# A change to a kernel

A Trainium2 kernel in raw Bass. Each change is traced through the code before it is run; then its result is given, and at the end why.

## The inputs

From the reference program:

~~~python
D_MODEL = 1024
BATCH = 1
SEQ = 512
DEPTH = 2
N_MIXERS = 2
N_RET_LAYERS = (DEPTH + 1) // 2
N_GDN_LAYERS = DEPTH // 2
RET_HEADS = 4
RET_QK_DIM = D_MODEL // RET_HEADS
RET_V_DIM = 2 * D_MODEL // RET_HEADS
RET_QK_W = RET_HEADS * RET_QK_DIM
RET_V_W = RET_HEADS * RET_V_DIM
RET_IN_W = 2 * RET_QK_W + 2 * RET_V_W
RET_CHUNK = 128
ROPE_BASE = 10000.0
GDN_HEADS = 8
GDN_K_DIM = D_MODEL // GDN_HEADS
GDN_V_DIM = D_MODEL // GDN_HEADS
GDN_QK_W = GDN_HEADS * GDN_K_DIM
GDN_V_W = GDN_HEADS * GDN_V_DIM
GDN_CONV_CH = 2 * GDN_QK_W + GDN_V_W
GDN_IN_W = GDN_CONV_CH + GDN_V_W + 2 * GDN_HEADS
GDN_CHUNK = 64
CONV_WIDTH = 4
D_FF = 4 * D_MODEL
EPS = 1e-6
kernel_name = "hybrid_retention_gated_deltanet_trunk"
_drawn_inputs = setup_inputs
def setup_inputs(seed: int = 0) -> dict:
    key = jax.random.key(seed)
    ks = jax.random.split(key, 16)
    nr, nd = N_RET_LAYERS, N_GDN_LAYERS
    nrm = jax.random.normal
    x = nrm(ks[0], (BATCH, SEQ, D_MODEL), jnp.float32)
    norm_gains = 1.0 + 0.02 * nrm(ks[1], (DEPTH, 4, D_MODEL), jnp.float32)
    ret_w_in = nrm(ks[2], (nr, D_MODEL, RET_IN_W), jnp.float32) * D_MODEL ** -0.5
    ret_gn_gain = 1.0 + 0.02 * nrm(ks[3], (nr, RET_V_W), jnp.float32)
    ret_w_out = nrm(ks[4], (nr, RET_V_W, D_MODEL), jnp.float32) * RET_V_W ** -0.5
    gdn_w_in = nrm(ks[5], (nd, D_MODEL, GDN_IN_W), jnp.float32) * D_MODEL ** -0.5
    gdn_conv_w = nrm(ks[6], (nd, CONV_WIDTH, GDN_CONV_CH), jnp.float32) * CONV_WIDTH ** -0.5
    gdn_a_log = jnp.log(jax.random.uniform(ks[7], (nd, GDN_HEADS), jnp.float32, 1.0, 16.0))
    dt = jnp.exp(jax.random.uniform(ks[8], (nd, GDN_HEADS), jnp.float32,
                                    float(np.log(1e-3)), float(np.log(1e-1))))
    gdn_dt_bias = dt + jnp.log(-jnp.expm1(-dt))
    gdn_norm_gain = 1.0 + 0.02 * nrm(ks[9], (nd, GDN_V_DIM), jnp.float32)
    gdn_w_out = nrm(ks[10], (nd, GDN_V_W, D_MODEL), jnp.float32) * GDN_V_W ** -0.5
    mlp_w_up = nrm(ks[11], (DEPTH, D_MODEL, D_FF), jnp.float32) * D_MODEL ** -0.5
    mlp_w_down = nrm(ks[12], (DEPTH, D_FF, D_MODEL), jnp.float32) * D_FF ** -0.5
    return {"x": x, "norm_gains": norm_gains,
            "ret_w_in": ret_w_in, "ret_gn_gain": ret_gn_gain, "ret_w_out": ret_w_out,
            "gdn_w_in": gdn_w_in, "gdn_conv_w": gdn_conv_w, "gdn_a_log": gdn_a_log,
            "gdn_dt_bias": gdn_dt_bias, "gdn_norm_gain": gdn_norm_gain, "gdn_w_out": gdn_w_out,
            "mlp_w_up": mlp_w_up, "mlp_w_down": mlp_w_down}
def setup_inputs(seed=0):
    import zlib
    import numpy as np
    out = dict(_drawn_inputs(seed))
    spreads = {}
    factors = {}
    for name, (base, spread) in spreads.items():
        noise = np.random.default_rng([zlib.crc32(name.encode()), seed]).standard_normal(out[name].shape)
        drawn = base * np.exp(spread * noise) if base else spread * noise
        out[name] = __import__('jax').numpy.asarray(drawn.astype(out[name].dtype))
    for name, factor in factors.items():
        out[name] = (out[name] * factor).astype(out[name].dtype)
    return out
~~~

## The kernel

This version passes the check below. Parts that the changes do not touch are left out, as marked.

~~~python
from contextlib import ExitStack
import numpy as np
import concourse.bass as bass
from concourse import mybir
F32 = mybir.dt.float32
F32R = mybir.dt.float32r
U8 = mybir.dt.uint8
BF16 = mybir.dt.bfloat16
ALU = mybir.AluOpType
ACT = mybir.ActivationFunctionType
AX = mybir.AxisListType
P = 128
D = 1024
T = 512
KT = D // P
TT = T // P
# ... lines 17 to 26 left out
GC = 512
# ... lines 28 to 55 left out
def hybrid_trunk(nc, x, norm_gains, ret_w_in, ret_gn_gain, ret_w_out, gdn_w_in, gdn_conv_w, gdn_a_log,
# ... lines 57 to 66 left out
    resid = plan.tile("resid", [P, TT, D], F32)
# ... lines 68 to 70 left out
    w_raw = plan.tile("w_raw", [P, 2, CK, GC], F32)
    w_hi = plan.tile("w_hi", [P, 2, CK, GC], F32R)
    w_lo = plan.tile("w_lo", [P, 2, CK, GC], F32R)
    gains_at = plan.place(8 * KB)
    gains = plan.tile("gains", [P, 2, D], F32, gains_at)
    SS_MIX, ROOT_MIX, SS_RES, ROOT_RES, NEWTON, RSTD_MIX, RSTD_RES, EPS_COL, SS_HALF, HALF_EPS = \
        0, 1, 2, 3, 4, 7, 8, 9, 10, 11
    eps = stat[:, EPS_COL, 0:1]
    big_at = plan.place(0)
    def big(name, shape, dtype, kb):
        made = plan.tile(name, shape, dtype, big_at + int(kb * KB))
        size = int(np.prod(shape[1:])) * {U8: 1, BF16: 2}.get(dtype, 4)
        assert big_at + int(kb * KB) + size <= nc.sbuf_usable_end
        return made
    normed = big("normed", [P, 2, D], F32, 64)
    mix = big("mix", [P, TT, D], F32, 80)
    warm = big("warm", [P, P + T], BF16, 0)
    raw_side = [big(f"raw_side{n}", [P, CK, GC], F32, 80 + 8 * n) for n in range(2)]
    RAW = [w_raw[:, 0, :, :], w_raw[:, 1, :, :]] + [t[:, :, :] for t in raw_side]
    qk_t = big("qk_t", [P, 2 * KT, T], F32, 0)
    v_tm = big("v_tm", [P, TT, 2 * D], F32, 32)
    gate = big("gate", [P, TT, 2 * D], F32, 64)
    rope_tmp = big("rope_tmp", [P, 4, T], F32, 64)
    rope = big("rope", [P, 2, T], F32, 72)
    score = plan.tile("score", [P, 2, TT, T], F32, act_at)
    decay = plan.tile("decay", [P, RH, T], F32, act_at + 16 * KB)
    bn = plan.tile("bn", [P, RH * TT, 16], F32, act_at + 24 * KB)
    centred = plan.tile("centred", [P, 3, RV], F32, act_at + 26 * KB)
    BN_MEAN, BN_VAR, BN_ROOT, BN_NEWTON, BN_RSTD = 6, 7, 8, 9, 12
    y_hi = big("y_hi", [P, VT, T], F32R, 0)
    y_lo = big("y_lo", [P, VT, T], F32R, 32)
    hid_hi = big("hid_hi", [P, HALF_TILES, T], F32R, 0)
    hid_lo = big("hid_lo", [P, HALF_TILES, T], F32R, 32)
    relu = big("relu", [P, 4, T], F32, 64)
    side_hi = [big(f"side_hi{n}", [P, CK, GC], F32R, 8 * n) for n in range(4)]
    side_lo = [big(f"side_lo{n}", [P, CK, GC], F32R, 32 + 8 * n) for n in range(4)]
# ... lines 107 to 112 stand in the diff
    gv = big("gv", [P, GH, T], F32, 16)
    gq = big("gq", [P, GH, T], F32, 32)
    gz = big("gz", [P, 2, TT, GC], F32, 48)
    neg_l_t = big("neg_l_t", [P, UNITS, P], F32, 64)
    k_tok = [plan.tile("k_tok0", [P, UNITS // 2, P], F32, gains_at), big("k_tok1", [P, UNITS // 2, P], F32, 64)]
    x_in = big("x_in", [P, GH, P], F32, 72)
    o_in = big("o_in", [P, GH, P], F32, 76)
    block_l = big("block_l", [P, BLOCK, BLOCK], F32, 56)
    block_tmp = big("block_tmp", [P, BLOCK, BLOCK], F32, 60)
    attn = big("attn", [P, UNITS, P], F32, 80)
    go_hi = big("go_hi", [P, KT, T], F32R, 0)
    go_lo = big("go_lo", [P, KT, T], F32R, 32)
    ba_hi = big("ba_hi", [P, KT, P], F32R, 32)
    ba_lo = big("ba_lo", [P, KT, P], F32R, 36)
    ba_t = big("ba_t", [P, T], F32, 56)
    ba_cols = big("ba_cols", [P, TT, 2 * GH], F32, 58)
    conv_rows = big("conv_rows", [CONV * 3 * KT, P], F32, 59)
    ba_raw = big("ba_raw", [P, KT, 2 * GH], F32, 96.25)
    col = big("col", [P, 13, UNITS], F32, 96.25)
    (BETA, G, NEG_GCUM, EXP_G, EXP_TOT, EXP_REST, SS_K, SS_Q, R_K, N_K, R_Q, S_U, S_V) = range(13)
    EXP_G_Q = SS_Q
    z_gain = big("z_gain", [P, P], F32, 97.875)
    conv_w = big("conv_w", [P, CONV, 3 * KT], F32, 98.875)
    head_rows = big("head_rows", [P, 4, GH], F32, 99.25)
    g_rows = big("g_rows", [UNITS, P], F32, 62)
    g_spread = nc.dram_tensor("g_spread", (UNITS, P), F32, kind="Internal").ap()
    ct = plan.tile("ct", [P, 16, UNITS], F32, dump_at)
    inv_t = plan.tile("inv_t", [P, UNITS, P], F32, act_at)
    upright = plan.tile("upright", [P, UNITS, BLOCK], F32, act_at + 16 * KB)
    half_prod = plan.tile("half_prod", [P, UNITS, BLOCK], F32, act_at + 20 * KB)
    pair = [plan.tile(f"pair{n}", [P, UNITS // 2, 2 * BLOCK], F32, act_at + (24 + 4 * n) * KB) for n in range(2)]
    states = [plan.tile(f"state{n}", [P, GH, P], F32, act_at + (16 + 12 * n) * KB) for n in range(2)]
    o_sq = plan.tile("o_sq", [P, GH, P], F32, act_at + 20 * KB)
    v_new = plan.tile("v_new", [P, GH, P], F32, act_at + 24 * KB)
# ... lines 147 to 168 left out
    with ExitStack() as ctx:
        bank = [ctx.enter_context(nc.psum_tensor(f"bank{n}", [P, T], F32)) for n in range(8)]
        sems = {}
        def sem(name):
            if name not in sems:
                sems[name] = ctx.enter_context(nc.semaphore(name))
            return sems[name]
# ... lines 176 to 209 left out
        def _(sp):
            def stream(start, groups, w, chunks, col0=0):
# ... lines 212 to 218 left out
                if c0 == 0:
                    sp.dma_start(resid[:, 0, :], x[0, 0:P, :]).then_inc(sem("x_landed0"), 16)
                    sp.dma_start(gains[:, 1, :], norm_gains[0, 0, :].partition_broadcast(P))\
                        .then_inc(sem("gains_landed"), 16)
                    load(0, 0, slice(col0, col0 + GC))
                    load(0, 1, slice(col0, col0 + GC))
                    for m in (2, 3):
                        sp.dma_start(resid[:, m, :], x[0, m * P:(m + 1) * P, :]).then_inc(sem(f"x_landed{m}"), 16)
                    for j in range(2):
                        sp.dma_start(raw_side[j][:, :, :], rows[:, j * CK:(j + 1) * CK, GC:2 * GC])\
                            .then_inc(sem(f"side_landed{j}"), 16)
                    sp.wait_ge(sem("dve_low"), 1)
                with sp.Fori(0 if c0 else 2, groups) as g:
                    cols = bass.ds(sp.snap(g * GC + col0), GC)
# ... lines 233 to 236 left out
                    stream(up, 4, mlp_w_up[layer], 2, half * FF // 2)
                    stream(down, 2, mlp_w_down[layer, half * FF // 2:(half + 1) * FF // 2, :], 4)
            stream(RET_QK, 12, ret_w_in[0], 2)
            stream(RET_OUT, 2, ret_w_out[0], 4)
            sp.dma_start(ba_raw[:, :, :], gdn_w_in[0].rearrange("(k p) n -> p k n", p=P)[:, :, 4 * D:GDN_IN])\
                .then_inc(sem("ba_landed"), 16)
            stream_mlp(0)
            for start, first in ((GDN_K, D), (GDN_V, 2 * D), (GDN_Q, 0), (GDN_Z, 3 * D)):
                stream(start, 2, gdn_w_in[0], 2, first)
            stream(GDN_OUT, 2, gdn_w_out[0], 2)
            stream_mlp(1)
            for m in range(TT):
                sp.wait_ge(sem("residual_low"), m + 1)
                sp.dma_start(out[0, m * P:(m + 1) * P, 0:GC], resid[:, m, 0:GC]).then_inc(sem("stored"), 16)
                sp.wait_ge(sem("residual_done"), 3 * TT + m + 1)
                sp.dma_start(out[0, m * P:(m + 1) * P, GC:D], resid[:, m, GC:D]).then_inc(sem("stored"), 16)
            sp.wait_ge(sem("stored"), 16 * 2 * TT)
        @block.gpsimd
        def _(pool):
            def low_part(raw, before, slot, pieces=1):
                for half in range(2):
                    pool.wait_ge(w_high, before + (half + 1))
                    for n in range(pieces):
                        k = half * CK // 2 + n
                        kt = slice(k, k + CK // 2 // pieces)
                        done = nc.gpsimd.tensor_tensor(LO[slot][:, kt, :], RAW[raw][:, kt, :],
                                                       HI[slot][:, kt, :].bitcast(F32), ALU.subtract)
                    done.then_inc(w_ready, 1)
            def low_parts(first, last):
                with pool.Fori(first // 2, last // 2) as i:
                    for s in range(2):
                        low_part(s, i * 4 + 2 * s, s)
            def low_side(c, slot, pieces=1):
                low_part(c if c < 4 else c % 2, 2 * c, slot, pieces)
# ... lines 271 to 277 stand in the diff
                    pool.wait_ge(sem("acts_transposed"), TT * (b - 1) + m + 3)
                    pool.wait_ge(sem("gains_landed"), GAINS_LANDED[b])
                    share = normed[:, m, GC:2 * GC]
                    nc.gpsimd.tensor_tensor(share, resid[:, m, GC:2 * GC], gains[:, 1, GC:2 * GC], ALU.mult)\
                        .then_inc(sem("share_gained"), 1)
            pool.memset(warm[:, :], 0.0).then_inc(sem("warm_cleared"), 1)
            low_side(0, 0)
            pool.wait_ge(w_high, 4)
            second = slice(CK // 2, CK)
            nc.gpsimd.tensor_tensor(LO[1][:, second, :], RAW[1][:, second, :], HI[1][:, second, :].bitcast(F32),
                                    ALU.subtract).then_inc(w_ready, 2)
            for j in (2, 3):
                low_side(j, HEAD_SLOTS[0][j])
            low_parts(4, RET_OUT[1] + 2)
            for n in range(RH * TT):
                h, m = n // TT, n % TT
                pool.wait_ge(sem("y_centred"), n + 1)
                y = gate[:, m, h * RV:(h + 1) * RV]
                nc.gpsimd.tensor_tensor(y, y, centred[:, n % 3, :], ALU.mult).then_inc(sem("y_gated"), 1)
            low_parts(RET_OUT[1] + 2, FIRST_CHUNK[1] - 2)
            low_side(FIRST_CHUNK[1] - 2, TAIL_SLOTS[2])
            low_side(FIRST_CHUNK[1] - 1, TAIL_SLOTS[3])
            norm_share(1)
            low_head(1)
            low_parts(FIRST_CHUNK[1] + 4, FIRST_CHUNK[2] - 2)
            low_side(FIRST_CHUNK[2] - 2, TAIL_SLOTS[2])
            low_side(FIRST_CHUNK[2] - 1, TAIL_SLOTS[3])
            norm_share(2)
            low_side(GDN_K[1], 0)
            low_side(GDN_K[1] + 1, 1)
            pool.wait_ge(bank_full, 4 * GDN_K[0])
            pool.memset(ba_hi[:, :, :].bitcast(F32), 0.0)
            pool.memset(ba_lo[:, :, :].bitcast(F32), 0.0).then_inc(sem("ba_cleared"), 1)
            low_side(GDN_K[1] + 2, HEAD_SLOTS[2][2])
            low_side(GDN_K[1] + 3, HEAD_SLOTS[2][3])
            low_parts(GDN_K[1] + 4, GDN_Q[1])
            def bound(h):
                pool.wait_ge(sem("tri_exped"), h + 1)
                units = attn[:, h * TT:(h + 1) * TT, :]
                nc.gpsimd.affine_select(units, units, [[0, TT], [1, P]], ALU.is_ge, 0.0, base=0, channel_multiplier=-1)                    .then_inc(sem("decay_made"), 1)
            for n in range(4):
                bound(2 * n)
                bound(2 * n + 1)
                low_side(GDN_Q[1] + n, n % 2)
            for c in range(GDN_Z[1], GDN_OUT[1]):
                low_side(c, c % 2, 2)
            pool.wait_ge(chunk_used, GDN_Z[2] + 2)
            pool.memset(inv_t[:, batch_units(0), :], 0.0).then_inc(sem("inv_t_cleared"), 1)
            pool.wait_ge(bank_full, 4 * GDN_OUT[0])
            pool.memset(inv_t[:, batch_units(1), :], 0.0).then_inc(sem("inv_t_cleared"), 1)
            pool.wait_ge(sem("inv_t_cleared"), 2)
            pool.wait_ge(sem("blocks_flipped"), 2)
            for batch in range(2):
                pool.memset(pair[batch][QUARTERS[0], :, BLOCK:2 * BLOCK], 0.0).then_inc(sem("pair_seeded"), 1)
                pool.wait_ge(sem("pair_seeded"), 3 * batch + 1)
                for i in range(2):
                    nc.gpsimd.tensor_copy(pair[batch][QUARTERS[i], :, small_cells(i)],
                                          upright[QUARTERS[i], batch_units(batch), :]).then_inc(sem("pair_seeded"), 1)
                pool.wait_ge(sem("pair_seeded"), 3 * batch + 3)
            for q in QUARTERS:
                nc.gpsimd.tensor_copy(inv_t[q, batch_units(1), q], flipped[q, batch_units(1), :])\
                    .then_inc(sem("late_seeded"), 1)
            pool.wait_ge(sem("late_seeded"), 4)
            low_part(0, 2 * GDN_OUT[1], 0)
            pool.wait_ge(emptied, 4 * GDN_OUT[0])
            for p in range(2):
                for m in range(TT):
                    z = gz[:, p, m, :].rearrange("p (h e) -> p h e", h=4)
                    nc.gpsimd.tensor_tensor(z, z, z_gain[:, :].rearrange("p (o e) -> p o e", o=1)
                                            .broadcast_to([P, 4, P]), ALU.mult).then_inc(sem("z_gained"), 1)
# ... lines 348 to 361 left out
            norm_share(3)
# ... lines 363 to 367 left out
        def _(pe):
            def three(dst, sta_hi, sta_lo, mov_hi, mov_lo, first, last):
                pe.matmul(dst, sta_hi, mov_hi, start=first, stop=False)
                pe.matmul(dst, sta_hi, mov_lo, start=False, stop=False)
                return pe.matmul(dst, sta_lo, mov_hi, start=False, stop=last)
            def part(c, j, parity, chunks, m, features_out, a_hi, a_lo, tokens=slice(0, T), fresh=False, slot=None,
                     halfway=None):
                hi, lo = HI[j % 2 if slot is None else slot], LO[j % 2 if slot is None else slot]
                mm = slice(m * P, (m + 1) * P)
                dst = bank[4 * parity + m][:, tokens] if features_out else bank[4 * parity + m][:, :]
                for kt in range(CK):
                    if fresh and kt % (CK // 2) == 0:
                        pe.wait_ge(w_ready, c * 2 + (2 * j + 1 + kt // (CK // 2)))
                    if halfway and kt == CK // 2:
                        halfway()
                    k = j * CK + kt
                    ends = (k == 0, k == chunks * CK - 1)
                    if features_out:
                        done = three(dst, hi[:, kt, mm], lo[:, kt, mm], a_hi[:, k, tokens], a_lo[:, k, tokens], *ends)
                    else:
                        done = three(dst, a_hi[:, k, mm], a_lo[:, k, mm], hi[:, kt, :], lo[:, kt, :], *ends)
                return done
            def group(c, parity, chunks, features_out, a_hi, a_lo, aside={}, tiles=None, ahead=None):
                for j in range(chunks):
                    if tiles is not None:
                        pe.wait_ge(tiles[0], tiles[1] + CK * (j + 1))
                    for m in range(4):
                        if ahead and j == 0:
                            ahead(m)
                        done = part(c, j, parity, chunks, m, features_out, a_hi, a_lo, fresh=m == 0)
                        if j == chunks - 1:
                            done.then_inc(bank_full, 1)
                        elif m == 3:
                            done.then_inc(chunk_used, 1)
                        if (j, m) in aside:
                            aside[j, m]()
# ... lines 404 to 413 stand in the diff
                    done = pe.transpose(turned(m, k), normed[:, m % 2, k * P:(k + 1) * P], ident)
                done.then_inc(sem("acts_transposed"), 1)
            def last_group(norm, start, a_hi, a_lo):
                g0, c0, _ = start
                c = c0 + 2
                pe.wait_ge(emptied, 4 * g0)
                for m, j in ((0, 0), (1, 0), (0, 1), (1, 1), (2, 0), (3, 0), (2, 1), (3, 1)):
                    if (m, j) == (3, 1):
                        turn_tile(norm, 0)
                    done = part(c, j, 1, 2, m, False, a_hi, a_lo, fresh=m == 0,
                                halfway=(lambda: turn_tile(norm, 1)) if (m, j) == (3, 1) else None)
                    if j:
                        done.then_inc(bank_full, 1)
                    elif m == 3:
                        done.then_inc(chunk_used, 1)
            def tail(norm, start, a_hi, a_lo):
                g0, c0, _ = start
                c = c0 + 4
                def one(m, j):
                    done = part(c, j, 1, 4, m, False, a_hi, a_lo, fresh=m == 0, slot=TAIL_SLOTS[j])
                    if j == 3:
                        done.then_inc(bank_full, 1)
                    elif m == 3:
                        done.then_inc(chunk_used, 1)
                pe.wait_ge(emptied, 4 * g0)
                for m in range(4):
                    one(m, 0)
                for j in range(1, 4):
                    one(0, j)
                    one(1, j)
                if norm == 4:
                    for m in (2, 3):
                        for j in range(1, 4):
# ... lines 447 to 882 left out
        def _(act):
# ... lines 884 to 912 left out
            def load_gains(b):
                for n, row in enumerate(GAIN_ROWS[b]):
                    if row is not None:
                        act.dma_start(gains[:, n, :], norm_gains[row[0], row[1], :].partition_broadcast(P))\
                            .then_inc(sem("gains_landed"), 16)
            def root(m, ss, to, bias, done):
                act.activation(stat[:, to, m:m + 1], stat[:, ss, m:m + 1], ACT.Sqrt, scale=1.0 / D, bias=bias)\
                    .then_inc(sem(done), 1)
            def sum_squares(src, m, where):
                chain.link(act.activation(dump[:, 0:src.shape[-1]], src, ACT.Square, accum_out=stat[:, where, m:m + 1]))
            def tail_splits(start):
                g0, c0, u0 = start
                act.wait_ge(chunk_used, u0 + 3 + 1)
                split_one(c0 + 4 + 2, TAIL_SLOTS[2])
                split_one(c0 + 4 + 3, TAIL_SLOTS[3])
            def half_squares(b):
                for m in range(TT):
                    act.wait_ge(emptied, 4 * (NEXT_GROUP[b] - 2) + m + 1)
                    act.activation(dump[:, 0:GC], mix[:, m, 0:GC], ACT.Square, accum_out=stat[:, SS_HALF, m:m + 1])\
                        .then_inc(sem("half_squared"), 1)
                    act.wait_ge(sem("half_squared"), TT * (b - 1) + m + 1)
            def mix_root(b, m):
                if b == 0:
                    return
                if b % 2:
                    act.wait_ge(bank_full, 4 * (NEXT_GROUP[b] - 1) + m + 1)
                    act.activation(dump[:, 0:GC], bank[4 + m][:, :], ACT.Square, accum_out=stat[:, SS_MIX, m:m + 1])\
                        .then_inc(sem("bank_squared"), 1)
                    act.wait_ge(sem("bank_squared"), TT * (b // 2) + m + 1)
                else:
                    act.wait_ge(emptied, 4 * (NEXT_GROUP[b] - 1) + m + 1)
                    sum_squares(mix[:, m, GC:2 * GC], m, SS_MIX)
                act.wait_ge(sem("half_eps_made"), TT * b)
                root(m, SS_MIX, ROOT_MIX, stat[:, HALF_EPS, m:m + 1], "mix_rooted")
            def resid_root(b, m):
                if b:
                    act.wait_ge(sem("residual_done"), TT * (b - 1) + m + 1)
                else:
                    act.wait_ge(sem(f"x_landed{m}"), 16)
# ... lines 952 to 960 stand in the diff
                act.wait_ge(sem("acts_transposed"), TT * b + m + 1)
                for first, n, src in turned_pieces(m):
                    done = act.activation(act_hi[:, first:first + n, m * P:(m + 1) * P], src, ACT.Copy)
                    if (first + n) % 4 == 0:
                        done.then_inc(sem("act_high"), 1)
            def head_splits(b, first, last):
                c = FIRST_CHUNK[b]
                for j in range(first, last):
                    split_one(c + j, HEAD_SLOTS[b][j])
            def third_split(start):
                g0, c0, u0 = start
                act.wait_ge(chunk_used, u0 + 1)
                split_one(c0 + 4, 0)
            def norms_of_last_mlp(ready):
                c, slots = FIRST_CHUNK[3], HEAD_SLOTS[3]
                mix_root(3, 0)
                mix_root(3, 1)
                resid_root(3, 0)
                act.wait_ge(chunk_used, ready)
                split_half(c, slots[0], 0)
                resid_root(3, 1)
                norm_share(3, 0)
                norm_share(3, 1)
                high_acts(3, 0)
                split_half(c, slots[0], 1)
                high_acts(3, 1)
                mix_root(3, 2)
                act.wait_ge(bank_full, 4 * NEXT_GROUP[3])
                head_splits(3, 1, 2)
# ... lines 990 to 995 stand in the diff
                high_acts(3, 3)
            def norms(b, ready):
                if b == 3:
                    norms_of_last_mlp(ready)
                    return
                mix_root(b, 0)
                mix_root(b, 1)
                resid_root(b, 0)
                if b:
                    norm_share(b, 0)
                resid_root(b, 1)
                if b:
                    norm_share(b, 1)
                    act.wait_ge(chunk_used, ready)
                if b:
                    head_splits(b, 0, 1)
                    high_acts(b, 0)
                    high_acts(b, 1)
                else:
                    act.wait_ge(w_landed[0], 16)
                    for m in range(2):
                        high_acts(0, m)
                        kt = slice(m * CK // 2, (m + 1) * CK // 2)
                        act.activation(HI[0][:, kt, :], w_raw[:, 0, kt, :], ACT.Copy).then_inc(w_high, 1)
                mix_root(b, 2)
                head_splits(b, 1, 2)
                mix_root(b, 3)
                resid_root(b, 2)
# ... lines 1024 to 1029 stand in the diff
                high_acts(b, 3)
            act.dma_start(resid[:, 1, :], x[0, P:2 * P, :]).then_inc(sem("x_landed1"), 16)
            act.dma_start(square[:, :, :], square_c).then_inc(sem("const_landed"), 16)
            act.wait_ge(sem("eps_set"), 1)
            chain.link(act.activation(stat[:, ROOT_MIX, 0:1], eps, ACT.Sqrt))
            norms(0, 0)
            act.dma_start(rope[:, :, :], rope_c).then_inc(sem("rope_landed"), 16)
            act.wait_ge(sem("normed"), TT)
            act.dma_start(gains[:, :, :].rearrange("p a n -> p (a n)"), ret_gn_gain[0].partition_broadcast(P))\
                .then_inc(sem("gn_gain_landed"), 16)
            third_split(RET_QK)
            for i in range(4):
                if i == 1:
                    act.wait_ge(bank_full, 4)
                    split_one(5, 1)
                elif i:
                    splits(RET_QK, i, 2, first=2 if i == 2 else 1)
                for m in range(4):
                    empty(RET_QK, i, i % 2, m, qk_t[:, 4 * i + m, :])
            with act.Fori(0, 2) as i2:
                for p in range(2):
                    i = i2 * 2 + p
                    splits(RET_V, i, 2)
                    for m in range(4):
                        empty(RET_V, i, p, m, v_tm[:, m, bass.ds(i * GC, GC)])
            act.wait_ge(sem("roped"), KT)
            for i in range(4):
                splits(RET_G, i, 2)
                if i == 3:
                    act.dma_start(decay[:, :, :], decay_c).then_inc(sem("decay_landed"), 16)
                for m in range(4):
                    empty(RET_G, i, i % 2, m, gate[:, m, i * GC:(i + 1) * GC], ACT.Silu)
            act.wait_ge(sem("gate_gained"), 4 * TT)
            load_gains(1)
# ... lines 1064 to 1097 left out
            def mlp(layer):
# ... lines 1099 to 1109 left out
                for half, (up, down) in enumerate(MLP[layer]):
# ... lines 1111 to 1119 left out
                    if half == 0:
                        for m in range(TT):
                            empty(down, 0, 0, m, mix[:, m, 0:GC])
                        splits(down, 1, 4)
                        for m in range(TT):
                            empty(down, 1, 1, m, mix[:, m, GC:2 * GC])
# ... lines 1126 to 1133 left out
            act.wait_ge(sem("normed"), 2 * TT)
            act.wait_ge(sem("normed_share"), 2)
# ... lines 1136 to 1309 left out
                    if h == 4 and between:
                        between()
                    if h % 4 == 0:
                        act.wait_ge(sem("o_out"), 2 * n + 1 + h // 4)
                    done = act.activation(o_sq[:, h, :], outs[:, h, n, :], ACT.Square, accum_out=on[:, n, 0, h:h + 1])
                done.then_inc(sem("o_squared"), 1)
                act.wait_ge(sem("o_squared"), n + 1)
                act.activation(on[:, n, 1, :], on[:, n, 0, :], ACT.Sqrt, scale=1.0 / P, bias=eps)\
                    .then_inc(sem("o_rooted"), 1)
            def scaled_heads(dst, b, q, n, column, done):
                for r in range(4):
                    h = 4 * q + r
                    u = h * TT + n
                    last = act.activation(dst[:, h, :], bank[b][:, r * P:(r + 1) * P], ACT.Copy,
                                          scale=col[:, column, u:u + 1])
                last.then_inc(sem(done), 1)
            for n in range(TT):
                if n:
                    square_out(n - 1)
                if n >= 2:
                    high_out(n - 2)
                for q in range(2):
                    act.wait_ge(sem("v_new_full"), 2 * n + q + 1)
                    scaled_heads(v_new, q, q, n, S_V, "v_new_made")
                    if n:
                        act.wait_ge(sem("cols_q"), 1)
                        act.wait_ge(sem("q_stated"), 2 * (n - 1) + q + 1)
                        act.wait_ge(sem("o_out"), 2 * (n - 1) + q + 1)
                        scaled_heads(o_in, 6 + q, q, n, EXP_G_Q, "o_in_made")
            act.wait_ge(sem("state_full"), 2 * (TT - 1))
            load_gains(3)
            square_out(TT - 1, lambda: high_out(TT - 2))
            high_out(TT - 1)
            splits(GDN_OUT, 0, 2, first=2)
# ... lines 1344 to 1351 stand in the diff
        def _(dve):
            chain = Chain(dve, "dve_step")
            link = chain.link
            def inv_root(x, root, temp, out_, scale=1.0, add=EPS, sign=1):
                t = [temp(n) for n in range(3)]
                dve.tensor_scalar(t[0], x, scale, add, ALU.mult, ALU.add)
                link(dve.reciprocal(t[1], root))
                if x.shape[-1] == 1:
                    link(dve.tensor_scalar(t[2], t[0], t[1], t[1], ALU.mult, ALU.mult))
                    link(dve.tensor_scalar(t[2], t[2], -0.5 * sign, 1.5 * sign, ALU.mult, ALU.add))
                    return dve.tensor_scalar(out_, t[2], t[1], None, ALU.mult)
                link(dve.tensor_tensor(t[2], t[0], t[1], ALU.mult))
                link(dve.tensor_tensor(t[2], t[2], t[1], ALU.mult))
                link(dve.tensor_scalar(t[2], t[2], -0.5, 1.5, ALU.mult, ALU.add))
                return dve.tensor_tensor(out_, t[1], t[2], ALU.mult)
            def col_of(n, m):
                return stat[:, n, m:m + 1]
            def first_half(b, more):
                g0 = NEXT_GROUP[b] - 2
                dve.wait_ge(sem("gains_landed"), GAINS_LANDED[b])
                dve.wait_ge(emptied, 4 * g0)
                for m in range(TT):
                    take_out(b, 0, m, more)
                for m in range(TT):
                    dve.wait_ge(sem("half_squared"), TT * (b - 1) + m + 1)
                    dve.tensor_scalar(col_of(HALF_EPS, m), col_of(SS_HALF, m), 1.0 / D, EPS, ALU.mult, ALU.add)\
                        .then_inc(sem("half_eps_made"), 1)
                    dve.tensor_tensor(mix[:, m, 0:GC], mix[:, m, 0:GC], gains[:, 0, 0:GC], ALU.mult)\
                        .then_inc(sem("half_gained"), 1)
            def take_out(b, p, m, more):
                dve.wait_ge(bank_full, 4 * (NEXT_GROUP[b] - 2 + p) + m + 1)
                dst = mix[:, m, p * GC:(p + 1) * GC]
                if p and not more:
                    dve.wait_ge(sem("bank_squared"), TT * (b // 2) + m + 1)
                    dve.tensor_tensor(dst, bank[4 + m][:, :], gains[:, 0, GC:2 * GC], ALU.mult).then_inc(emptied, 1)
                elif more:
                    dve.tensor_tensor(dst, dst, bank[4 * p + m][:, :], ALU.add).then_inc(emptied, 1)
                else:
                    dve.tensor_copy(dst, bank[4 * p + m][:, :]).then_inc(emptied, 1)
            def mix_rstd(b, m):
                dve.wait_ge(sem("mix_rooted"), TT * (b - 1) + m + 1)
                link(inv_root(col_of(SS_MIX, m), col_of(ROOT_MIX, m), lambda n: col_of(NEWTON + n, m),
                              col_of(RSTD_MIX, m), 1.0 / D, col_of(HALF_EPS, m)))
            def add_mix(b, m):
                dve.wait_ge(sem("half_gained"), TT * b)
                high = slice(GC, 2 * GC)
                dve.wait_ge(emptied, 4 * (NEXT_GROUP[b] - 1) + m + 1)
                if b % 2 == 0:
                    link(dve.tensor_tensor(mix[:, m, high], mix[:, m, high], gains[:, 0, high], ALU.mult))
                dve.scalar_tensor_tensor(resid[:, m, :], mix[:, m, :], col_of(RSTD_MIX, m), resid[:, m, :],
                                         ALU.mult, ALU.add).then_inc(sem("residual_done"), 1)
            def norm_tile(b, m):
                if b:
                    dve.wait_ge(sem("residual_done"), TT * (b - 1) + m + 1)
# ... lines 1406 to 1411 stand in the diff
                elif b:
                    dve.wait_ge(sem("acts_transposed"), TT * (b - 1) + m + 3)
                if b == 0:
                    dve.wait_ge(sem("gains_landed"), GAINS_LANDED[0])
                cols = slice(0, GC if b and m < 2 else D)
                dve.scalar_tensor_tensor(normed[:, m % 2, cols], resid[:, m, cols], col_of(RSTD_RES, m),
                                         gains[:, 1, cols], ALU.mult, ALU.mult).then_inc(sem("normed"), 1)
            def last_tile(m):
                low, high = slice(0, GC), slice(GC, 2 * GC)
                take_out(4, 1, m, True)
                dve.wait_ge(emptied, 4 * (NEXT_GROUP[4] - 1) + m + 1)
                gained = normed[:, m % 2, high]
                link(dve.tensor_tensor(gained, mix[:, m, high], gains[:, 0, high], ALU.mult))
                mix_rstd(4, m)
                dve.wait_ge(sem("half_gained"), TT * 4)
                dve.scalar_tensor_tensor(resid[:, m, low], mix[:, m, low], col_of(RSTD_MIX, m), resid[:, m, low],
                                         ALU.mult, ALU.add).then_inc(sem("residual_low"), 1)
                dve.scalar_tensor_tensor(resid[:, m, high], gained, col_of(RSTD_MIX, m), resid[:, m, high],
                                         ALU.mult, ALU.add).then_inc(sem("residual_done"), 1)
            def low_acts(b, m):
                for first, n, src in turned_pieces(m):
                    if first % 4 == 0:
                        dve.wait_ge(sem("act_high"), 2 * (TT * b + m) + first // 4 + 1)
                    where = (slice(None), slice(first, first + n), slice(m * P, (m + 1) * P))
                    done = dve.tensor_tensor(act_lo[where], src, act_hi[where].bitcast(F32), ALU.subtract)
                    if (first + n) % 4 == 0:
                        done.then_inc(sem("act_low"), 1)
            def norms(b, more=False):
                if b == 4:
                    for m in range(TT):
                        last_tile(m)
                elif b:
                    take_out(b, 1, 0, more)
                    mix_rstd(b, 0)
                    take_out(b, 1, 1, more)
                    add_mix(b, 0)
                    mix_rstd(b, 1)
                    add_mix(b, 1)
                if b == 4:
                    return
                norm_tile(b, 0)
                norm_tile(b, 1)
                low_acts(b, 0)
                if more:
                    take_out(b, 1, 2, more)
                low_acts(b, 1)
                if b and not more:
                    take_out(b, 1, 2, more)
                if b == 0:
                    first = slice(0, CK // 2)
                    dve.wait_ge(w_high, 3)
                    dve.tensor_tensor(LO[1][:, first, :], RAW[1][:, first, :], HI[1][:, first, :].bitcast(F32),
# ... lines 1464 to 1473 stand in the diff
            dve.memset(stat[:, :, :], EPS).then_inc(sem("eps_set"), 1)
            dve.wait_ge(sem("eps_set"), 1)
            norms(0)
            dve.wait_ge(sem("rope_landed"), 16)
            cos, sin = rope[:, 0, :], rope[:, 1, :]
            for n in range(KT):
                dve.wait_ge(emptied, 2 * n + 2)
                x1, x2 = qk_t[:, 2 * n, :], qk_t[:, 2 * n + 1, :]
                dve.tensor_tensor(rope_tmp[:, 0, :], x1, cos, ALU.mult)
                dve.tensor_tensor(rope_tmp[:, 1, :], x2, sin, ALU.mult)
                dve.tensor_tensor(rope_tmp[:, 2, :], x1, sin, ALU.mult)
                link(dve.tensor_tensor(rope_tmp[:, 3, :], x2, cos, ALU.mult))
                dve.tensor_tensor(x1, rope_tmp[:, 0, :], rope_tmp[:, 1, :], ALU.subtract)
                dve.tensor_tensor(x2, rope_tmp[:, 2, :], rope_tmp[:, 3, :], ALU.add).then_inc(sem("roped"), 1)
                dve.wait_ge(sem("roped"), n + 1)
            dve.wait_ge(sem("gn_gain_landed"), 16)
            with dve.Fori(0, 4) as i:
                for m in range(TT):
                    dve.wait_ge(emptied, i * 4 + (4 * RET_G[0] + m + 1))
                    g = gate[:, m, bass.ds(i * GC, GC)]
                    dve.tensor_tensor(g, g, gains[:, :, :].rearrange("p a n -> p (a n)")[:, bass.ds(i * GC, GC)],
                                      ALU.mult).then_inc(sem("gate_gained"), 1)
            dve.wait_ge(sem("gate_gained"), 4 * TT)
            dve.wait_ge(sem("decay_landed"), 16)
            def decayed(h):
                for i in range(TT):
                    dve.wait_ge(sem("scored"), TT * h + i + 1)
                    if h >= 2:
                        dve.wait_ge(sem("attended"), TT * (h - 1))
                    dve.tensor_tensor(score[:, h % 2, i, i * P:T], bank[i][:, 0:T - i * P],
                                      decay[:, h, 0:T - i * P], ALU.mult).then_inc(sem("decayed"), 1)
            def inverted(n):
                dve.wait_ge(sem("gn_rooted"), n + 1)
# ... lines 1507 to 1805 left out
~~~

## The check

Each version is built for the chip and then run in the instruction-level simulator with its race detector on. The run must end, and the outputs must be finite and agree with the reference within bounds. A version can fail by a data race, a semaphore race, a deadlock, NaN or inf, wrong values, a read of memory that it has not written, or a refusal by the build. The simulator fills memory that was never written with NaN and refuses most reads of bytes that still belong to an earlier tile.

## Change 1, to the kernel above

~~~diff
--- before.py
+++ after.py
@@ -107,6 +107,8 @@
     HI = [w_hi[:, 0, :, :], w_hi[:, 1, :, :]] + [t[:, :, :] for t in side_hi]
     LO = [w_lo[:, 0, :, :], w_lo[:, 1, :, :]] + [t[:, :, :] for t in side_lo]
     TAIL_SLOTS = (0, 1, 0, 2)
+    SHARED = (0, 0, 2, 5)
+    NORMED = (0, 4, 8, 11)
     HEAD_SLOTS = [(0, 1, 4, 5), (0, 1, 3, 4), (0, 1, 3, 4), (0, 1, 4, 5)]
     relu_sq = big("relu_sq", [P, 4, T], F32, 72)
     gk = big("gk", [P, GH, T], F32, 0)
@@ -271,7 +273,14 @@
             def low_head(b):
                 c = FIRST_CHUNK[b]
                 for j in (0, 1, 2, 3):
+                    if b > 1 and j == 2:
+                        third_share(b)
                     low_side(c + j, HEAD_SLOTS[b][j])
+            def third_share(b):
+                pool.wait_ge(sem("residual_done"), TT * (b - 1) + 3)
+                pool.wait_ge(sem("acts_transposed"), TT * b + 1)
+                nc.gpsimd.tensor_tensor(normed[:, 0, :], resid[:, 2, :], gains[:, 1, :], ALU.mult)\
+                    .then_inc(sem("share_gained"), 1)
             def norm_share(b):
                 for m in range(2):
                     pool.wait_ge(sem("residual_done"), TT * (b - 1) + m + 1)
@@ -404,10 +413,13 @@
             def turn_tile(b, m):
                 if b and m < 2:
                     pe.wait_ge(emptied, 4 * (NEXT_GROUP[b] - 1))
-                pe.wait_ge(sem("normed"), TT * b + m + 1)
+                if b > 1 and m == 2:
+                    pe.wait_ge(sem("normed_share"), SHARED[b] + 3)
+                else:
+                    pe.wait_ge(sem("normed"), NORMED[b] + (m if b > 1 and m == 3 else m + 1))
                 if m < 2:
                     if b:
-                        pe.wait_ge(sem("normed_share"), 2 * (b - 1) + m + 1)
+                        pe.wait_ge(sem("normed_share"), SHARED[b] + m + 1)
                 else:
                     pe.wait_ge(sem("act_low"), 2 * (TT * b + m))
                 for k in range(KT):
@@ -952,9 +964,9 @@
                 sum_squares(resid[:, m, :], m, SS_RES)
                 root(m, SS_RES, ROOT_RES, eps, "resid_rooted")
             def norm_share(b, m):
-                act.wait_ge(sem("share_gained"), 2 * (b - 1) + m + 1)
+                act.wait_ge(sem("share_gained"), SHARED[b] + m + 1)
                 act.wait_ge(sem("rstd_made"), TT * b + m + 1)
-                share = normed[:, m, GC:2 * GC]
+                share = normed[:, 0, :] if m == 2 else normed[:, m, GC:2 * GC]
                 act.activation(share, share, ACT.Copy, scale=stat[:, RSTD_RES, m:m + 1])\
                     .then_inc(sem("normed_share"), 1)
             def high_acts(b, m):
@@ -990,6 +1002,7 @@
                 mix_root(3, 3)
                 resid_root(3, 2)
                 head_splits(3, 2, 3)
+                norm_share(3, 2)
                 resid_root(3, 3)
                 head_splits(3, 3, 4)
                 high_acts(3, 2)
@@ -1024,6 +1037,8 @@
                 if b == 2:
                     act.wait_ge(bank_full, 4 * NEXT_GROUP[b])
                 head_splits(b, 2, 3)
+                if b == 2:
+                    norm_share(2, 2)
                 resid_root(b, 3)
                 head_splits(b, 3, 4)
                 high_acts(b, 2)
@@ -1344,8 +1359,8 @@
             splits(GDN_OUT, 1, 2, last=1)
             half_squares(3)
             norms(3, GDN_OUT[2] + 2)
-            act.wait_ge(sem("normed"), 4 * TT)
-            act.wait_ge(sem("normed_share"), 6)
+            act.wait_ge(sem("normed"), NORMED[3] + 3)
+            act.wait_ge(sem("normed_share"), SHARED[3] + 3)
             load_gains(4)
             mlp(1)
         @block.vector
@@ -1406,6 +1421,8 @@
                 dve.wait_ge(sem("resid_rooted"), TT * b + m + 1)
                 inv_root(col_of(SS_RES, m), col_of(ROOT_RES, m), lambda n: col_of(NEWTON + n, m),
                          col_of(RSTD_RES, m), 1.0 / D).then_inc(sem("rstd_made"), 1)
+                if b > 1 and m == 2:
+                    return
                 dve.wait_ge(sem("rstd_made"), TT * b + m + 1)
                 if m >= 2:
                     dve.wait_ge(sem("acts_transposed"), TT * b + m - 1)
@@ -1464,10 +1481,14 @@
                                       ALU.subtract).then_inc(sem("dve_low"), 1)
                 if b:
                     take_out(b, 1, 3, more)
-                    for m in (2, 3):
-                        mix_rstd(b, m)
-                        add_mix(b, m)
-                norm_tile(b, 2)
+                    mix_rstd(b, 2)
+                    add_mix(b, 2)
+                    mix_rstd(b, 3)
+                    if b > 1:
+                        norm_tile(b, 2)
+                    add_mix(b, 3)
+                if b < 2:
+                    norm_tile(b, 2)
                 norm_tile(b, 3)
                 low_acts(b, 2)
                 low_acts(b, 3)
~~~

### Trace

1. The hunks, in order.
   - Constants: `SHARED = (0, 0, 2, 5)` and `NORMED = (0, 4, 8, 11)` become per-norm bases for the semaphores `share_gained`/`normed_share` and `normed`.
   - Pool: `low_head(b)` calls a new `third_share(b)` before `j == 2` when `b > 1`. It multiplies `resid[:, 2, :]` by `gains[:, 1, :]` into `normed[:, 0, :]` and increments `share_gained`.
   - PE `turn_tile`: for `b > 1`, tile 2 waits on `normed_share` instead of `normed`, and the other bases change.
   - ACT `norm_share`: base `SHARED[b]`; for `m == 2` it scales the whole of `normed[:, 0, :]`.
   - ACT `norms_of_last_mlp`: adds `norm_share(3, 2)`.
   - ACT `norms`: adds `norm_share(2, 2)` when `b == 2`.
   - ACT, before `load_gains(4)`: waits become 14 and 8.
   - DVE `norm_tile`: returns after `rstd_made` for `b > 1 and m == 2`.
   - DVE `norms`: tile 2's rstd moves between `mix_rstd(b, 3)` and `add_mix(b, 3)` for `b > 1`.

2. `normed` counts. DVE increments it at the end of `norm_tile`. Norms 0 and 1 give 4 each, total 8. Norms 2 and 3 skip m = 2, so they give 3 each: 11, then 14. The bases 0, 4, 8, 11 match. PE for b = 2 waits 9, 10 for tiles 0 and 1, and for tile 3 `8 + 3` = 11. ACT's final wait is `11 + 3` = 14. The printed wait `2 * TT` = 8 after norm 1 is still exact. This count closes.

3. `normed_share` and `share_gained` as intended. Norm 1 gives 2, so `SHARED[2]` = 2. `SHARED[3]` = 5 presumes that norm 2 gives 3 increments: two from pool's `norm_share(2)` and one from `third_share(2)`. The final wait 8 presumes three more for norm 3. Whether each increment has a caller is taken up in step 6.

4. Norms 0 and 1, changed or not? For b = 1, PE waits `NORMED[1] + m + 1` = 5 to 8 and `SHARED[1] + m + 1` = 1, 2, equal to the old values. ACT's `norm_share(1, 0)` and `(1, 1)` wait 1 and 2, as before. On DVE the calls for b = 1 run `mix_rstd(1, 2)`, `add_mix(1, 2)`, `mix_rstd(1, 3)`, `add_mix(1, 3)`, then `norm_tile(1, 2)`: the old loop unrolled. For b = 0 only the two `norm_tile` calls run. In `low_head(1)` the test `b > 1` is false. Nothing differs before norm 2.

5. DVE and ACT order in norm 2, taking tile 2's rstd first. ACT issues `mix_root(2, 2)`, `head_splits(2, 1, 2)`, `mix_root(2, 3)`, `resid_root(2, 2)`. DVE issues `mix_rstd(2, 2)`, `add_mix(2, 2)` (`residual_done` 7), `mix_rstd(2, 3)`, then `norm_tile(2, 2)`, which waits `residual_done` 7 and `resid_rooted` 11. `mix_rooted` for tile 3 is issued by ACT before `resid_root(2, 2)`, so `mix_rstd(2, 3)` does not wait on something behind tile 2's root. `rstd_made` reaches 11, and the early return follows. `add_mix(2, 3)` then raises `residual_done` to 8. DVE is next held in `norm_tile(2, 3)` by `wait_ge(sem("resid_rooted"), 12)`, which ACT supplies in `resid_root(2, 3)`, after the new `norm_share(2, 2)`.

6. Who raises `share_gained` to 5? ACT's new call `norm_share(2, 2)` runs `act.wait_ge(sem("share_gained"), SHARED[b] + m + 1)` = 2 + 2 + 1 = 5. The increments are on pool only: two in `norm_share(b)`, one in `third_share(b)`. `third_share` is a new name, called only from `low_head`, so it runs for b = 2 only if `low_head(2)` runs.
   - Pool's printed stream has `norm_share(1)` followed by `low_head(1)`.
   - After `norm_share(2)` it has no `low_head`. It spells the head out: `low_side(GDN_K[1], 0)`, `low_side(GDN_K[1] + 1, 1)`, `wait_ge(bank_full, 4 * GDN_K[0])`, two memsets of `ba_hi`/`ba_lo`, `low_side(GDN_K[1] + 2, HEAD_SLOTS[2][2])`, `low_side(GDN_K[1] + 3, HEAD_SLOTS[2][3])`.
   - The diff puts no `third_share(2)` into that sequence.
   Therefore after `norm_share(2)` the count is 2 + 2 = 4, and nothing in this stretch of pool code raises it.

7. Can a later increment supply the fifth? The next one on pool is in `norm_share(3)`, behind the printed body and lines 348 to 361. Its first wait is `residual_done` at `TT * 2 + 1` = 9, a value DVE reaches only in norm 3, after the whole gated mixer. Pool does not get near it anyway. `low_side(GDN_K[1] + 3, ...)` waits on `w_high` for that chunk, which ACT's `head_splits(b, 3, 4)` produces, and that stands after `norm_share(2, 2)` in ACT's own program. So pool waits on ACT, and ACT waits on pool.

8. The other engines at that point. PE in `turn_tile(2, 2)` waits `normed_share` at `SHARED[2] + 3` = 5. ACT increments that in `norm_share(2, 2)`, so PE is held as well. DVE is held at `resid_rooted` 12, as in step 5. SP's load stream depends on chunks being consumed and cannot raise `share_gained`. No engine has a path round the wait.

9. Could ACT avoid the new call? It is guarded by `if b == 2:` in the general `norms`; only `b == 3` returns early. Directly above, the same block holds `act.wait_ge(bank_full, 4 * NEXT_GROUP[b])` under the same test, so the branch belongs to the gated mixer's norm. The call line for `norms(2, ...)` is among lines left out, but pool's `norm_share(2)` and `SHARED[3]` = 5 both rest on that norm running.

10. The remaining places, briefly. `third_share(3)` presumably belongs to a `low_head(3)` in lines 363 to 367, which are left out. Its write of `normed[:, 0, :]` waits `acts_transposed` 13, meaning PE has finished transposing tile 0 from that slot. It reads `resid[:, 2, :]` after `residual_done` 11, and GpSimd handles SBUF operands only here, which is legal. `gains` row 1 was already awaited in `norm_share(3)` by `gains_landed`. ACT's in-place scale waits both `share_gained` and `rstd_made`. These close, but norm 3 is never reached.

11. Weighing. No data race or build refusal appears before norm 2. The missing pool producer for norm 2's third share leaves `share_gained` at 4 against a wait for 5, on every schedule. ACT stops there; PE, DVE and pool stop behind it. The forecast is a deadlock in the gated mixer's norm.

Verdict before the run: it deadlocks (chance of passing: 3 in 100).

### Result

The version deadlocked.

~~~text
DeadlockException: Deadlock detected!
simulate(): machine quiescent with 12 timeline(s) still parked — deadlock:
  Core 0: PL waits for ACT, ACT waits for PL.
  The program has branches, so an instruction said to be still to come may never run.
  Core 0: PL is stuck at I-815 (TensorTensor, kernel.py:264): w_high (Sem102) is 134 and must be >= 135. ACT I-8856 (Activation, kernel.py:900) would add 1, but comes 4 instructions after I-8849, where ACT is stuck; 89 more instructions would add to it.
  Core 0: ACT is stuck at I-8849 (EventSemaphore, just before kernel.py:970): share_gained (Sem122) is 4 and must be >= 5. PL I-973 (TensorTensor, kernel.py:290) would add 1, but comes 93 instructions after I-815, where PL is stuck; 2 more instructions would add to it.
  Core 0: SP is stuck at I-11867 (FusedRegOps, just before kernel.py:219): w_ready (Sem103) is 134 an
~~~

## Trying a fix

Step 6 found this fault: ACT's unmet wait for `share_gained` 5 against 4 is its missing `third_share(2)`, and PL's `w_high` 134 against 135 is step 7's loop. The call belongs before `low_side(GDN_K[1] + 2, HEAD_SLOTS[2][2])`, matching `low_head`. SP's line is cut.

~~~diff
--- before.py
+++ after.py
@@ -318,4 +318,5 @@
             pool.memset(ba_hi[:, :, :].bitcast(F32), 0.0)
             pool.memset(ba_lo[:, :, :].bitcast(F32), 0.0).then_inc(sem("ba_cleared"), 1)
+            third_share(2)
             low_side(GDN_K[1] + 2, HEAD_SLOTS[2][2])
             low_side(GDN_K[1] + 3, HEAD_SLOTS[2][3])
~~~

Pool now raises `share_gained` to 5 after `residual_done` 7 and `acts_transposed` 9. Neither needs chunk `GDN_K[1] + 2`'s low part, so ACT can pass and split the last head chunk. `SHARED[3]` = 5 then holds. The main risk is a left-out wait that still counts twelve `normed` increments after norm 2, or a later writer of `gains` or `normed` ordered through one. A pass is likely. Chance of passing: 83 in 100.

The patched version passed the check.

The pass confirms that `third_share(2)` was the missing producer and bears out the forecast; its named risk, a left-out wait for twelve `normed` increments, was a guess and did not come true in the simulator. The patched version was not run on a chip. The patch cures the fault and keeps the change whole. The third chunk's low part now follows the share. A call just before `low_side(GDN_K[1] + 3, HEAD_SLOTS[2][3])` should also break the cycle (not run).

## Why change 1 failed

The deciding rule comes from the code: the increments that a wait counts must be reachable without anything that the waiter issues after that wait. Before the change, DVE's `norm_tile` made tile 2's whole product and PE waited on `normed` for it, so pool's hand-written head owed nobody a share. A chip would hang too (not run); the Trainium skill's page on debugging hangs lists unsatisfiable semaphore waits as a cause.

The trace in hindsight. Step 6 decided it, and step 7 closed the cycle between ACT and pool as the message shows. Step 9 rested on the left-out `norms(2, ...)` call; the reported wait for 5 settles that it runs. Step 10 presumed a `low_head(3)` in left-out lines; I-973 plus "2 more instructions" makes three further increments, which agrees with two from `norm_share(3)` and one from `third_share(3)`, and the patched version ran through norm 3. Step 8's stops of PE and DVE are not named in the part of the message shown, so they remain likely only.

To carry over. When a change moves one engine's work to another inside a helper and adds waits for it, count the increments per call of the wait. Check that every norm really calls the helper, since one stream may write its sequence out by hand.
